# A change to a kernel

A Trainium2 kernel in raw Bass. Each change is traced through the code before it is run; then its result is given, and at the end why.

## The inputs

From the reference program:

~~~python
D_MODEL = 2048
BATCH = 1
SEQ = 256
DEPTH = 2
POOL_WIDTH = D_MODEL // 2
POOL_WINDOWS = (2, 4, 8, 16)
POOL_GROUP = POOL_WIDTH // len(POOL_WINDOWS)
HEAD_DIM = 128
N_HEADS = (D_MODEL - POOL_WIDTH) // HEAD_DIM
N_KV = 2
GROUP_SIZE = N_HEADS // N_KV
ATT_WIDTH = N_HEADS * HEAD_DIM
KV_WIDTH = N_KV * HEAD_DIM
CMP_LEN = 32
CMP_STRIDE = 16
SLC_LEN = 64
SLC_TOPK = 16
WIN = 512
Q_BLOCK = 128
SLC_Q_CHUNK = 32
D_FF = -(-8 * D_MODEL // (3 * 256)) * 256
IN_COLS = POOL_WIDTH + ATT_WIDTH + 6 * KV_WIDTH + 3 * N_HEADS
NORM_EPS = 1e-6
NEG_INF = -1e30
FORCE_BONUS = 1e3
kernel_name = "hymba_pool_nsa_alibi_adaln_block"
_drawn_inputs = setup_inputs
def setup_inputs(seed: int = 0) -> dict:
    key = jax.random.key(seed)
    ks = jax.random.split(key, 17)
    f32 = jnp.float32
    nrm = lambda k, shape, s: jax.random.normal(k, shape, f32) * s
    L = DEPTH
    return {
        "x": nrm(ks[0], (BATCH, SEQ, D_MODEL), 1.0),
        "c": nrm(ks[1], (BATCH, D_MODEL), 1.0),
        "w_ada": nrm(ks[2], (L, D_MODEL, 6 * D_MODEL), 0.5 * D_MODEL ** -0.5),
        "b_ada": nrm(ks[3], (L, 6 * D_MODEL), 0.02),
        "norm_g": 1.0 + nrm(ks[4], (L, 2, D_MODEL), 0.05),
        "w_in": nrm(ks[5], (L, D_MODEL, IN_COLS), D_MODEL ** -0.5),
        "q_gain": 1.0 + nrm(ks[6], (L, HEAD_DIM), 0.05),
        "k_gain": 1.0 + nrm(ks[7], (L, 3, HEAD_DIM), 0.05),
        "pe_cmp": nrm(ks[8], (L, 2, CMP_LEN, HEAD_DIM), 0.5),
        "w_cmp1": nrm(ks[9], (L, 2, CMP_LEN * HEAD_DIM, HEAD_DIM), (CMP_LEN * HEAD_DIM) ** -0.5),
        "w_cmp2": nrm(ks[10], (L, 2, HEAD_DIM, HEAD_DIM), HEAD_DIM ** -0.5),
        "w_pool": nrm(ks[11], (L, len(POOL_WINDOWS), POOL_GROUP, POOL_GROUP), POOL_GROUP ** -0.5),
        "pool_scale": 1.0 + nrm(ks[12], (L, POOL_WIDTH), 0.05),
        "w_out": nrm(ks[13], (L, D_MODEL, D_MODEL), D_MODEL ** -0.5),
        "w_gate_up": nrm(ks[14], (L, D_MODEL, 2 * D_FF), D_MODEL ** -0.5),
        "w_down": nrm(ks[15], (L, D_FF, D_MODEL), D_FF ** -0.5),
    }
def setup_inputs(seed=0):
    import zlib
    import numpy as np
    out = dict(_drawn_inputs(seed))
    spreads = {}
    factors = {'q_gain': 8.0, 'k_gain': 8.0, 'pool_scale': 4.175}
    for name, (base, spread) in spreads.items():
        noise = np.random.default_rng([zlib.crc32(name.encode()), seed]).standard_normal(out[name].shape)
        drawn = base * np.exp(spread * noise) if base else spread * noise
        out[name] = __import__('jax').numpy.asarray(drawn.astype(out[name].dtype))
    for name, factor in factors.items():
        out[name] = (out[name] * factor).astype(out[name].dtype)
    return out
~~~

## The kernel

This version passes the check below. Parts that the changes do not touch are left out, as marked.

~~~python
from collections import namedtuple
from contextlib import ExitStack
import numpy as np
import concourse.bass as bass
from concourse import mybir
ALU = mybir.AluOpType
ACT = mybir.ActivationFunctionType
F32 = mybir.dt.float32
F32R = mybir.dt.float32r
I32 = mybir.dt.int32
X = mybir.AxisListType.X
P = 128
D, T, DEPTH = 2048, 256, 2
# ... lines 14 to 32 left out
T_U0, T_POOL, T_PASS2, T_MLP = 26, (32, 37), 44, 52
# ... lines 34 to 37 left out
PARTS = 3
LAST_KT = FF // P - PARTS * PART_KT
PART_UP, LAST_UP = PART_KT // 2, LAST_KT // 2
PART_G, LAST_G = PART_KT // 4, LAST_KT // 4
PART_TILES = 4 * PART_UP + 4 * PART_G
LAST_TILES = 4 * LAST_UP + 4 * LAST_G
TILES = T_MLP + PARTS * PART_TILES + LAST_TILES
# ... lines 45 to 54 left out
C_KV, C_Q, C_U, C_PASS1, C_PASS2, C_MLP = 0, 2, 4, 6, 10, 14
PART_CHUNKS = PART_UP + 4
CHUNKS = C_MLP + PARTS * PART_CHUNKS + LAST_UP + 4
assert CHUNKS % 2 == 0 and PART_CHUNKS % 2 == 0
STEP_PERIODS = (25, 26, 27, 28, 29, 30, 31, 33, 34, 35, 36, 38, 39, 40, 41, 42, 43, 44)
NSTEP = 16
SIDE, MID = 0, 1
POOLED_AT = (30, 31, 35, 36)
# ... lines 63 to 73 stand in the diff
    i = h - h0
    if i < 8 and (h0 or layer):
        return 2 * h0 + (i - 3 if i < 4 else i + 1)
    return 2 * h - 6
def ordered(events):
    return {name: i for i, (_, _, name) in enumerate(sorted(events, key=lambda e: e[:2]))}
S_USE = ordered(
# ... lines 81 to 91 stand in the diff
       (28, MID, "q 1")]
    + [(STEP_PERIODS[n + 1], SIDE, f"probs {n}") for n in range(NSTEP)]
    + [(MIX_AT[i], MID, f"mix {i}") for i in range(4)]
    + [(50 + j, 0, f"norm2 {j}") for j in range(0, 8, 2)])
B_USE = ordered(
    [(-9 + j, 0, f"norm1 {j}") for j in range(1, 8, 2)]
    + [(11, SIDE, "kv 0"), (14, SIDE, "kv 1"), (16, SIDE, "kv 2"), (23, SIDE, "q 0")]
    + [(STEP_PERIODS[4 * u + 2], SIDE, f"heads {u}") for u in range(4)]
# ... lines 100 to 121 left out
ADA_GROUPS = ada_groups()
ADA = ada_order()
GROUP = 8
# ... lines 125 to 138 stand in the diff
    sums, q = {}, FIRST_HALVES
    for layer, room, groups in stages:
        end = q + groups * GROUP
# ... lines 142 to 149 left out
ADA_SUMS = ada_schedule()
# ... lines 151 to 159 left out
    last, out = {}, []
# ... lines 161 to 173 left out
        n, before = last.get(s, (0, None))
        out.append((s, n, before))
        last[s] = (n + 1, q)
# ... lines 177 to 232 left out
        self.layer = self.part = None
# ... lines 234 to 240 left out
    def __init__(self, sem, per_layer, per_part=0, start=0):
        self.sem, self.per_layer, self.per_part, self.start = sem, per_layer, per_part, start
    def at(self, here, n):
        return here.value(n + self.start, self.per_layer, self.per_part)
class Bank:
    def __init__(self, tile, full, free):
        self.tile, self.full, self.free = tile, full, free
def build(nc, x_in, x_turned, stream, w_ada, vec, vec_all, c_row, const, gate_row, out):
    ctx = ExitStack()
    with ctx:
        def sb(name, shape, dt=F32):
            return ctx.enter_context(nc.sbuf_tensor(name, shape, dt))
# ... lines 253 to 262 left out
        gate = sb("gate", [P, D])
# ... lines 264 to 267 left out
        bufa = sb("bufa", [P, 2, 512])
        bufb = sb("bufb", [P, 2, 512])
# ... lines 270 to 298 left out
        ps = [ctx.enter_context(nc.psum_tensor(f"ps{b}", [P, 512], F32)) for b in range(8)]
        a_uses, b_uses = A_MLP + PARTS * 3 + 2, B_MLP + PARTS * 3 + 2
        bank_s = Bank(ps[4], count("s_full", len(S_USE)), count("s_free", len(S_USE), 0, 1))
        bank_m = Bank(ps[7], count("m_full", len(M_USE)), count("m_free", len(M_USE), 0, 1))
# ... lines 303 to 316 left out
        chunk_free = [count(f"chunk_free{b}", CHUNKS // 2, PART_CHUNKS // 2, 1) for b in range(4)]
# ... lines 318 to 339 left out
        def chunk_bank(c, tok):
            return 2 * (c % 2) + tok
# ... lines 342 to 359 left out
        def _(sp):
# ... lines 361 to 364 left out
            def load(n):
                s, cols = n % 4, tile_cols(n % TILES)
# ... lines 367 to 370 left out
                elif n % TILES == T_CMP2 + 4:
                    sp.wait_ge(bank_m.full.sem, n // TILES * len(M_USE) + M_USE["cmp out"] + 1)
                elif n >= 4:
                    sp.wait_ge(raw_free[s].sem, n // 4)
                sp.dma_start(raw[s][:, 0:cols], flat[n, :, 0:cols]).then_inc(raw_landed[s].sem, 16)
            def spread_gate(layer, n):
                i = 2 * layer + n
                sp.wait_ge(bank_m.free.sem, layer * len(M_USE) + M_USE[f"gate {n}"] + 2)
# ... lines 379 to 384 left out
                sp.dma_start(gate[:], gate_row[i:i + 1].partition_broadcast(P)).then_inc(gate_landed.sem, 16)
# ... lines 386 to 405 left out
        def _(pool):
# ... lines 407 to 418 left out
            for layer in range(DEPTH):
                here.layer = layer
                for t in range(TILES):
# ... lines 422 to 424 left out
                    if layer == 0 and t == 38:
                        pool.wait_ge(bank_s.full.sem, bank_s.full.at(here, S_USE["pooled 3"] + 1))
                    if layer == 0 and t == 43:
                        pool.wait_ge(bank_s.full.sem, bank_s.full.at(here, S_USE[f"scores {NSTEP - 1}"] + 1))
# ... lines 429 to 433 left out
                    if layer == 0 and t in X_AT:
                        n = X_AT.index(t)
                        cols = slice(n * 512, (n + 1) * 512)
# ... lines 437 to 439 left out
                    for q in ADA_SUMS.get((layer, t), ()):
                        if ADA_NEXT.get(q) is not None:
                            load_ada(ADA_NEXT[q])
        @block.tensor
        def _(pe):
            here = Place()
            def chunk(c):
                out = []
                for tok in range(TOKS):
# ... lines 449 to 456 stand in the diff
                bank, free, value = banks[tok]
                if first and a == 0:
                    pe.wait_ge(free, value)
# ... lines 460 to 513 left out
            def first_pair(which, t, chunks):
                meet, split = meeting(here.layer, which)[0], 8 * (which - 1)
                for tok in range(TOKS):
                    for i in range(2):
                        for a in range(2):
                            if tok == 0:
                                split_ready(t + i, a)
                            if i == 0:
# ... lines 522 to 528 left out
                                s, cols = (half_of(t) + a) % 4, slice(tok * P, (tok + 1) * P)
# ... lines 530 to 577 left out
            def norm_turn(which, j):
                bank, uses = (bank_a, A_USE) if j % 2 == 0 else (bank_b, B_USE)
                pe.wait_ge(bank.free.sem, bank.free.at(here, uses[f"norm{which} {j}"]))
# ... lines 581 to 593 left out
            def early_turn(layer, which, j):
                bank, uses = (bank_a, A_USE) if j == 0 else (bank_b, B_USE)
# ... lines 596 to 603 left out
            def norm(which, t0, chunks):
                split = 8 * (which - 1)
                first_pair(which, t0, chunks)
                for g in range(4):
                    for i, banks in enumerate(chunks):
                        if g == 0 and i < 2:
                            continue
                        t = t0 + len(chunks) * g + i
                        if g < 3 and i < 2:
                            norm_turn(which, 2 * g + 2 + i)
                        if t == 11 and which == 1:
                            kv_turn(0)
                        tile(t, banks, h_rows(g), g == 0, g == 3, None, split + 2 * g if i == 0 else None)
# ... lines 617 to 724 left out
            def cmp_scores(g):
# ... lines 726 to 730 left out
                else:
                    pe.wait_ge(bank_s.free.sem, bank_s.free.at(here, S_USE["q 1"] + 1))
# ... lines 733 to 737 left out
                mm.then_inc(bank_m.full.sem, 1)
            def scores(n):
                u, g, q, h, nk = step_of(n)
                pe.wait_ge(bank_s.free.sem, bank_s.free.at(here, S_USE[f"scores {n}"]))
# ... lines 742 to 754 left out
            def cmp_probs_turn(u):
                g, q = u // TOKS, u % TOKS
                pe.wait_ge(bank_s.free.sem, bank_s.free.at(here, S_USE[f"cmp probs {u}"]))
# ... lines 758 to 760 left out
            def head_out(n):
# ... lines 762 to 773 left out
                if r == REP - 1:
                    pe.wait_ge(bank_s.free.sem, bank_s.free.at(here, S_USE[f"cmp probs {u}"] + 1))
# ... lines 776 to 787 left out
            def pooled(i):
                pe.wait_ge(bank_s.free.sem, bank_s.free.at(here, S_USE[f"pooled {i}"]))
                t = T_POOL[i // 2]
                loaded(t)
                for tok in range(TOKS):
                    b = chunk_bank(C_U + i // 2, tok)
                    pe.wait_ge(chunk_free[b].sem, chunk_free[b].at(here, (C_U + i // 2) // 2 + 1))
# ... lines 795 to 805 left out
            def mix(i):
                pe.wait_ge(bank_a.free.sem, bank_a.free.at(here, A_USE[f"mix {i}"]))
                pe.wait_ge(bank_s.free.sem, bank_s.free.at(here, S_USE[f"pooled {i}"] + 1))
# ... lines 809 to 814 left out
            def gate_turn(t):
# ... lines 816 to 819 left out
                pe.wait_ge(bank_m.free.sem, bank_m.free.at(here, M_USE[f"gate {n}"]))
                pe.transpose(bank_m.tile[0:KT, 0:P], gate_col[:], ident).then_inc(bank_m.full.sem, 1)
# ... lines 822 to 843 left out
            def mlp_part(o, ups, groups, last=False):
                t0, c0 = T_MLP + o * PART_TILES, C_MLP + o * PART_CHUNKS
                def use(k):
# ... lines 847 to 849 left out
                def turn(k):
                    pe.wait_ge(bank_of(k).free.sem, bank_of(k).free.at(here, use(k)))
                    for tok in range(TOKS):
                        b = chunk_bank(c0 + k, tok)
                        pe.wait_ge(chunk_free[b].sem, chunk_free[b].at(here, (c0 + k) // 2 + 1))
                    for i in range(2):
                        for tok in range(TOKS):
                            at = (i * TOKS + tok) * P
                            src = tok * 256 + i * P
                            mm = pe.transpose(bank_of(k).tile[:, at:at + P], bufb[:, k % 2, src:src + P], ident)
                    mm.then_inc(bank_of(k).full.sem, 1)
                def middle(m):
                    for k in turned_at(o, ups, m):
# ... lines 863 to 870 stand in the diff
                    if n == 0:
                        for k in (2 * g, 2 * g + 1):
                            pe.wait_ge(bank_of(k).free.sem, bank_of(k).free.at(here, use(k) + 1))
                    tile(t0 + m, chunk(c0 + ups + n), a_rows(g), g == 0, g == groups - 1, lambda m=m: middle(m))
                if last:
                    last_pair(TILES - 2, chunk(c0 + ups + 3), (a_rows(0), a_rows(1)),
                              (here.layer + 1, 1) if here.layer < DEPTH - 1 else None)
            pe.sem_inc(gemm_done.sem, 8)
            for b in range(4):
                pe.sem_inc(chunk_free[b].sem, 1)
            for bank in (bank_s, bank_m, bank_a, bank_b):
                pe.sem_inc(bank.free.sem, 1)
            pe.sem_inc(bank_b.full.sem, 4)
            pe.sem_inc(bank_b.free.sem, 4)
            for s in range(4):
                pe.sem_inc(raw_free[s].sem, T_Q0[0] // 4)
            pe.wait_ge(ones_ready.sem, 1)
            pe.wait_ge(c_landed.sem, 32)
            for i in range(4):
                pe.matmul(ps[i][:], pooledT[0:1, 0, 0:P], (bufa, bufb)[i // 2][0:1, i % 2, :], start=True, stop=True)\
                    .then_inc(c_spread.sem, 1)
            pe.wait_ge(first_landed.sem, 16)
# ... lines 893 to 899 stand in the diff
                else:
                    norm(1, T_KV, chunks)
                for i, t in enumerate((*T_Q0, *T_Q1)):
# ... lines 903 to 959 left out
        def _(act):
            here = Place()
            def split_hi(t, a):
                h = half_of(t) + a
                if a == 0:
                    act.wait_ge(raw_landed[t % 4].sem, raw_landed[t % 4].at(here, 16 * (t // 4 + 1)))
                if here.layer or h >= UNSPLIT + 4:
                    act.wait_ge(gemm_done.sem, gemm_done.at(here, freed(here.layer, h) if here.part is None else 2 * h - 6))
                act.activation(whi[h % 4][:].rearrange("p k c -> p (k c)"),
                               raw[t % 4][:, a * 1024:(a + 1) * 1024], ACT.Copy).then_inc(hi_ready.sem, 1)
            def chunk_done(t, tok):
                act.wait_ge(gemm_done.sem, gemm_done.at(here, 2 * half_of(t) + 2 + tok + 1))
# ... lines 972 to 975 left out
            def copy_chunk(t, c, dst, squares=None):
                for tok in range(TOKS):
# ... lines 978 to 980 left out
                    act.activation(dst(tok), ps[chunk_bank(c, tok)][:], ACT.Copy)\
                        .then_inc(chunk_free[chunk_bank(c, tok)].sem, 1)
            def copy_selected():
                for tok in range(TOKS):
# ... lines 985 to 988 left out
                    act.activation(val[:, tok, 0, :], bank[:, 256:512], ACT.Copy)\
                        .then_inc(chunk_free[chunk_bank(C_KV + 1, tok)].sem, 1)
            def copy_window():
                for tok, bank in enumerate((bank_s, bank_m)):
                    chunk_done(11, tok)
                    b = chunk_bank(C_KV + 1, tok)
                    act.wait_ge(chunk_free[b].sem, chunk_free[b].at(here, (C_KV + 1) // 2 + 1))
                    act.sem_inc(bank.full.sem, 1)
# ... lines 997 to 999 left out
            def take(bank, use, dst, src, scale=1.0):
                act.wait_ge(bank.full.sem, bank.full.at(here, use + 1))
                act.activation(dst, src, ACT.Copy, scale=scale).then_inc(bank.free.sem, 1)
            def norm(which, t0):
                meet, old = meeting(here.layer, which)
# ... lines 1005 to 1014 stand in the diff
                def stage(j):
                    stage_block(j, 0)
                    stage_block(j, 1).then_inc(norm_staged.sem, 1)
                def modulate(j, i, src, cols):
                    k = 2 * j + i
                    return act.activation(bufa[:, j % 2, i * T + cols.start:i * T + cols.stop],
                                          src[:, i * T + cols.start:i * T + cols.stop],
# ... lines 1022 to 1039 left out
                split_hi(t0 + 1, 0)
                square(squares + 1, 3, 1, updated + 2, old)
                split_hi(t0 + 1, 1)
                act.wait_ge(rs_of_block.sem, 2 * meet + 2)
                for j in range(2):
                    stage_block(j, 1).then_inc(norm_staged.sem, 1)
                for j in range(8):
                    bank, uses = bank_uses[j % 2]
                    use = uses[f"norm{which} {j}"]
# ... lines 1049 to 1056 stand in the diff
                    modulate(j, 0, bank.tile, cols)
                    modulate(j, 1, bank.tile, cols).then_inc(bank.free.sem, 1)
                    act.wait_ge(bank.free.sem, bank.free.at(here, use + 1))
# ... lines 1060 to 1067 stand in the diff
            def first_norm():
                act.wait_ge(turned_landed.sem, 16)
                for i in range(8):
                    if i >= 2:
                        act.wait_ge(squares_summed.sem, i - 1)
                    act.activation(bufb[:, i % 2, :], xT[:, 2 * i:2 * i + 2, :].rearrange("p k t -> p (k t)"),
# ... lines 1074 to 1085 left out
                act.sem_inc(norm_staged.sem, 8)
                act.sem_inc(hi_ready.sem, UNSPLIT)
# ... lines 1088 to 1099 left out
            def exp(n):
                u, g, q, h, nk = step_of(n)
                act.wait_ge(bank_s.free.sem, bank_s.free.at(here, S_USE[f"scores {n}"] + 1))
# ... lines 1103 to 1124 left out
            def mixed(i):
                act.wait_ge(bank_a.full.sem, bank_a.full.at(here, A_USE[f"mix {i}"] + 1))
                if i % 2 == 1:
                    act.sem_inc(raw_free[T_POOL[i // 2] % 4].sem, 1)
# ... lines 1129 to 1133 left out
            def period(t, nxt):
# ... lines 1135 to 1145 left out
                if t == 15:
                    act.wait_ge(bank_s.full.sem, bank_s.full.at(here, S_USE["logits"] + 1))
                    act.sem_inc(raw_free[T_GL % 4].sem, 1)
# ... lines 1149 to 1152 left out
                if t == 17:
                    act.wait_ge(bank_s.full.sem, bank_s.full.at(here, S_USE["gates turned"] + 1))
# ... lines 1155 to 1158 left out
                if t == 20:
                    copy_chunk(T_Q0[3], C_Q, lambda tok: bufb[:, tok, :],
                               lambda tok: qT[:, tok, 4:8].rearrange("p h t -> p (h t)"))
                    if here.layer == 0:
                        act.sem_inc(raw_free[T_Q0[3] % 4].sem, 1)
                if t == 22:
                    act.wait_ge(bank_m.full.sem, bank_m.full.at(here, M_USE["hidden"] + 1))
                    act.sem_inc(raw_free[T_CMP1[3] % 4].sem, 1)
                    take(bank_m, M_USE["hidden"], uc[:, 0:2 * P], bank_m.tile[:, 0:2 * P])
                if t == 23:
                    act.wait_ge(bank_m.full.sem, bank_m.full.at(here, M_USE["hidden turned"] + 1))
# ... lines 1170 to 1176 left out
                if t == 26:
                    copy_chunk(25, C_Q + 1, lambda tok: bufb[:, tok, :], lambda tok: uc[:, tok * 512:(tok + 1) * 512])
                    if here.layer == 0:
                        act.sem_inc(raw_free[T_Q1[3] % 4].sem, 1)
# ... lines 1181 to 1230 left out
            def take_cmp():
                act.wait_ge(bank_m.full.sem, bank_m.full.at(here, M_USE["cmp out"] + 1))
                act.sem_inc(raw_free[T_CMP2 % 4].sem, 1)
# ... lines 1234 to 1237 left out
                act.activation(vcmp[0:CMP_ROWS].rearrange("p g d -> p (g d)"), bank_m.tile[0:CMP_ROWS, 256:512],
                               ACT.Copy)\
                    .then_inc(bank_m.free.sem, 1)
            def take_cmp_probs(u):
                act.wait_ge(bank_s.full.sem, bank_s.full.at(here, S_USE[f"cmp probs {u}"] + 1))
# ... lines 1243 to 1251 left out
            def take_queries(g, banks):
                for tok, (bank, uses) in enumerate(banks):
                    take(bank, uses[f"q {g}"], qT[:, tok, REP * g:REP * (g + 1), :],
                         bank.tile[:].rearrange("p (r t) -> p r t", r=REP), qgs[:, 0:1])
            def mlp_part(o, ups, groups, last):
                t0, c0 = T_MLP + o * PART_TILES, C_MLP + o * PART_CHUNKS
                tiles = 4 * (ups + groups)
                def silu(k):
                    if k == 0 and o > 0:
                        act.wait_ge(x_updated.sem, x_updated.at(here, 16 + 8 * o))
                    for tok in range(TOKS):
# ... lines 1263 to 1278 stand in the diff
                    if last and m == tiles - 2:
                        split_hi(t0 + m + 1, 0)
                        split_hi(t0 + m + 1, 1)
                    if last and m >= 4 * ups and (m - 4 * ups) % groups == 0 and 0 <= n:
                        for tok in range(TOKS):
                            square(8 + 2 * n + tok, n, tok, 16 + 8 * o + 2 * n + tok + 1)
                    if not (last and m == tiles - 2):
                        split_hi(t0 + m + 1, 0)
                        split_hi(t0 + m + 1, 1)
# ... lines 1288 to 1293 left out
            for i in range(4):
                act.wait_ge(c_spread.sem, i + 1)
                act.activation(cond[:, i * 512:(i + 1) * 512], ps[i][:], ACT.Silu).then_inc(cond_ready.sem, 1)
# ... lines 1297 to 1313 left out
        def _(dve):
# ... lines 1315 to 1319 left out
            def split_lo(t, a):
                h = half_of(t) + a
                dve.wait_ge(hi_ready.sem, hi_ready.at(here, h + 1))
                dve.tensor_tensor(wlo[h % 4][:].rearrange("p k c -> p (k c)"),
                                  raw[t % 4][:, a * 1024:(a + 1) * 1024],
                                  whi[h % 4][:].rearrange("p k c -> p (k c)").bitcast(F32), ALU.subtract)\
                    .then_inc(lo_ready.sem, 1)
            def ada_sums(halves):
                for q in halves:
                    layer, vec, f, a, group, place = ADA[q]
                    g = ADA_GROUPS[group]
                    s, n, _ = ADA_SLOT[q]
                    dve.wait_ge((ada_first if q < FIRST_HALVES else ada_landed)[s].sem, 16 * (n + 1))
                    if vec in (G1, G2):
                        n_gate = 2 * layer + (vec == G2)
                        if n_gate and f == 0 and a == 1:
                            before = divmod(n_gate - 1, 2)
                            dve.wait_ge(bank_m.full.sem, before[0] * len(M_USE) + M_USE[f"gate {before[1]}"] + 1)
                        whole = gate_col[:, f:f + 1]
                    else:
                        which = (SH1, SC1, SH2, SC2).index(vec)
                        whole = mod[:, which, f:f + 1]
                    b = (layer * 6 + vec) * KT + f
                    half = group % 2 * 4 + place % g.n
                    start, total = half_sum[:, half:half + 1], whole
                    if a == 0:
                        start, total = nv[:, b:b + 1], start
                    if q >= g.n:
                        dve.wait_ge(ada_summed.sem, q - g.n + 1)
                    dve.tensor_tensor_reduce(ada_buf[s], ada_buf[s], cond[:, a * ADA_K:(a + 1) * ADA_K], 1.0, start,
                                             ALU.mult, ALU.add, total).then_inc(ada_summed.sem, 1)
                    if place < 2 * g.n - 1:
                        continue
                    first = g.first
                    if vec in (SC1, SC2):
                        b = NV_GAIN + (layer * 2 + (vec == SC2)) * KT + first
                        cols = mod[:, which, first:f + 1]
                        dve.wait_ge(ada_summed.sem, q + 1)
                        dve.scalar_tensor_tensor(cols, cols, 1.0, nv[:, b:b + g.n], ALU.add, ALU.mult)\
                            .then_inc(scale_ready.sem, 1)
            def rstd(v, width, done=None):
# ... lines 1361 to 1365 left out
                dve.tensor_scalar(v, v, 1.0 / width, EPS, ALU.mult, ALU.add).then_inc(dve_step.sem, 1)
                dve.wait_ge(dve_step.sem, step())
                inverse_root(v, y, e, done)
            def row_root(v, y, e, done):
# ... lines 1370 to 1378 left out
                dve.scalar_tensor_tensor(v, e, 5.0 / ROOT_STEP ** 4, y, ALU.add, ALU.mult).then_inc(done.sem, 1)
# ... lines 1380 to 1395 left out
            def last_times(tok, t, c, place):
# ... lines 1397 to 1400 left out
                dve.tensor_tensor(product[tok], ps[b][:], gate[:, 1536:2048], ALU.mult)\
                    .then_inc(chunk_free[b].sem, 1)
            def last_plus(tok, c, place):
                b = chunk_bank(c, tok)
                dve.wait_ge(chunk_free[b].sem, chunk_free[b].at(place, c // 2 + 1))
# ... lines 1406 to 1408 left out
                dve.tensor_tensor(xs, xs, product[tok], ALU.add).then_inc(x_updated.sem, 1)
            def norm(which, t0):
                meet, old = meeting(here.layer, which)
# ... lines 1412 to 1421 stand in the diff
                                             part_mean[:, tok:tok + 1], ALU.mult, ALU.add).then_inc(dve_step.sem, 1)
                    dve.wait_ge(dve_step.sem, step())
                    row_root(rs[:, tok:tok + 1], root[:, tok:tok + 1], root_err[:, tok:tok + 1], rs_of_block)
                def low(j, cols):
                    return dve.tensor_tensor(h_lo[:, 2 * j:2 * j + 2, cols],
                                             bufa[:, j % 2, :].rearrange("p (k t) -> p k t", k=2)[:, :, cols],
                                             h_hi[:, 2 * j:2 * j + 2, cols].bitcast(F32), ALU.subtract)
# ... lines 1429 to 1440 left out
                split_lo(t0, 0)
                split_lo(t0, 1)
                early_low(0)
                last_times(1, t, c, old)
                early_low(1)
                last_plus(1, c, old)
                split_lo(t0 + 1, 0)
# ... lines 1448 to 1466 stand in the diff
                    dve.tensor_tensor(four, four, root_row.unsqueeze(1).to_broadcast([P, 4, T]), ALU.mult)\
                        .then_inc(first_staged.sem, 1)
                def low(p):
# ... lines 1470 to 1492 left out
                dve.sem_inc(lo_ready.sem, UNSPLIT)
            def scale_heads(by, tok, rows, n):
                heads = rows.rearrange("p (n d) -> p n d", n=n)
                part = rows.shape[0]
                dve.tensor_tensor(heads, heads, by[0:part, tok, 0:n].unsqueeze(2).to_broadcast([part, n, DH]),
                                  ALU.mult).then_inc(stage_ready.sem, 1)
            def stage_rstd(c, n):
                for tok in range(TOKS):
                    b = chunk_bank(c, tok)
                    dve.wait_ge(chunk_free[b].sem, chunk_free[b].at(here, c // 2 + 1))
                rstd(ss[:, :, 0:n], DH)
            def window_keys():
                dve.wait_ge(bank_s.free.sem, bank_s.free.at(here, S_USE["kv"] + 1))
                dve.wait_ge(bank_m.free.sem, bank_m.free.at(here, M_USE["kv"] + 1))
# ... lines 1507 to 1509 left out
            def steepen(g):
                by = k_sb[:, K_UP + REP * g:K_UP + REP * (g + 1)].unsqueeze(1).to_broadcast([P, TOKS, REP])
                if g == 1:
                    dve.tensor_tensor(ss[:], ss[:], by, ALU.mult).then_inc(root_ready.sem, 1)
                    return
                dve.tensor_tensor(ss[:], ss[:], by, ALU.mult).then_inc(dve_step.sem, 1)
# ... lines 1516 to 1519 left out
            def blocks(i):
                if i == 0:
                    dve.wait_ge(bank_a.free.sem, bank_a.free.at(here, A_USE["kv 0"] + 1))
                    dve.wait_ge(bank_b.free.sem, bank_b.free.at(here, B_USE["kv 0"] + 1))
# ... lines 1524 to 1534 left out
            def sigmoid_gates():
                dve.wait_ge(bank_s.free.sem, bank_s.free.at(here, S_USE["gates turned"] + 1))
# ... lines 1537 to 1541 left out
            def silu_hidden():
# ... lines 1543 to 1553 left out
                last.then_inc(bank_m.free.sem, 1)
            def take_cmp():
                rows = pooledT[0:NC, 1, :]
                dve.wait_ge(bank_m.free.sem, bank_m.free.at(here, M_USE["cmp out"] + 1))
                rstd(ss_win[0:NC, 0, 0:KV], DH)
                scale_heads(ss_win, 0, rows, KV)
            def cmp_bias(g):
                use = M_USE[f"cmp scores {g}"]
# ... lines 1562 to 1564 left out
                dve.wait_ge(bank_m.full.sem, bank_m.full.at(here, use + 1))
                dve.tensor_tensor(scored, bank_m.tile[:, 0:n].rearrange("p (q r c) -> p q r c", q=TOKS, r=REP),
                                  far.unsqueeze(2).to_broadcast([P, TOKS, REP, NC]), ALU.add)\
                    .then_inc(bank_m.free.sem, 1)
                dve.wait_ge(bank_m.free.sem, bank_m.free.at(here, use + 1))
                slopes = k_sb[:, K_DOWN + REP * g:K_DOWN + REP * (g + 1)]
                dve.tensor_tensor(scored, scored, slopes.unsqueeze(1).unsqueeze(3).to_broadcast([P, TOKS, REP, NC]),
                                  ALU.mult).then_inc(dve_step.sem, 1)
# ... lines 1573 to 1592 left out
            def bias(n):
                u, g, q, h, nk = step_of(n)
                use = S_USE[f"scores {n}"]
                if n >= 2:
                    dve.wait_ge(bank_a.full.sem, bank_a.full.at(here, A_USE[f"probs {n - 2}"] + 1))
                dve.wait_ge(bank_s.full.sem, bank_s.full.at(here, use + 1))
# ... lines 1599 to 1631 left out
            def into_x(m, t, c, n, buf):
                if m in (0, 8):
                    dve.wait_ge(gate_landed.sem, 16 * (2 * here.layer + (m == 8) + 1))
                if here.layer == 0 and m < 4:
                    if m % 2 == 0:
                        dve.wait_ge(ada_summed.sem, X_FREE[m // 2])
                    for tok in range(TOKS):
                        b = chunk_bank(c, tok)
                        dve.wait_ge(gemm_done.sem, gemm_done.at(here, 2 * half_of(t) + 2 + tok + 1))
                        dve.tensor_tensor(x[:, tok, n * 512:(n + 1) * 512], ps[b][:], gate[:, n * 512:(n + 1) * 512],
                                          ALU.mult).then_inc(chunk_free[b].sem, 1)
                    for tok in range(TOKS):
                        b = chunk_bank(c, tok)
                        dve.wait_ge(chunk_free[b].sem, chunk_free[b].at(here, c // 2 + 1))
                    dve.sem_inc(x_updated.sem, 2)
                    return
                for tok in range(TOKS):
# ... lines 1649 to 1652 left out
                    dve.tensor_tensor(buf[:, tok, :], ps[b][:], gate[:, n * 512:(n + 1) * 512], ALU.mult)\
                        .then_inc(chunk_free[b].sem, 1)
                for tok in range(TOKS):
                    b = chunk_bank(c, tok)
                    dve.wait_ge(chunk_free[b].sem, chunk_free[b].at(here, c // 2 + 1))
# ... lines 1658 to 1716 left out
            def mlp_part(o, ups, groups, last):
                t0, c0 = T_MLP + o * PART_TILES, C_MLP + o * PART_CHUNKS
                tiles = 4 * (ups + groups)
                def times_up(k):
                    if k >= 2:
                        bank, base = (bank_a, A_MLP) if k % 2 == 0 else (bank_b, B_MLP)
                        dve.wait_ge(bank.full.sem, bank.full.at(here, base + 3 * o + (k - 2) // 2 + 1))
# ... lines 1724 to 1729 stand in the diff
                def rows(k):
                    bank = bank_a if k % 2 == 0 else bank_b
                    dve.wait_ge(ff_hi.sem, ff_hi.at(here, 6 * o + k + 1))
                    hi = a_hi[:, 2 * k:2 * k + 2, :].rearrange("p k t -> p (k t)").bitcast(F32)
                    dve.tensor_tensor(a_lo[:, 2 * k:2 * k + 2, :].rearrange("p k t -> p (k t)"), bank.tile[:],
# ... lines 1735 to 1741 stand in the diff
                    if last and m == tiles - 2:
                        split_lo(t0 + m + 1, 0)
                        split_lo(t0 + m + 1, 1)
                    if m >= 4 * ups and g == 0 and n >= 1:
                        down(n - 1)
                    if not (last and m == tiles - 2):
                        split_lo(t0 + m + 1, 0)
                        split_lo(t0 + m + 1, 1)
                    for k in turned_at(o, ups, m):
# ... lines 1751 to 1779 left out
def layer_stream(w_in, w_cmp1, w_cmp2, w_pool, w_out, w_gate_up, w_down, pool_m):
# ... lines 1781 to 1785 left out
    def chunk(w, first, kts):
        for g in range(0, len(kts), 4):
            put(w, kts[g:g + 4], np.arange(first, first + COLS))
    def in_turn(first_chunks):
        for g in range(4):
            for w, cols in first_chunks:
                put(w, every[4 * g:4 * g + 4], cols)
# ... lines 1793 to 1806 left out
    for kts in ([0, 1, 2, 3, 8, 9, 10, 11], [4, 5, 6, 7, 12, 13, 14, 15]):
        for n in range(4):
            chunk(w_out, n * COLS, kts)
    for part in range(PARTS + 1):
        ups = PART_UP if part < PARTS else LAST_UP
        first = part * PART_KT
# ... lines 1813 to 1820 stand in the diff
        for n in range(4):
            chunk(w_down, n * COLS, list(range(first, first + 2 * ups)))
    assert next(place, None) is None
    return out
def kernel(x, c, w_ada, b_ada, norm_g, w_in, q_gain, k_gain, pe_cmp, w_cmp1, w_cmp2, w_pool, pool_scale,
           w_out, w_gate_up, w_down):
    import concourse.bacc as bacc
    from concourse.bass_utils import run_bass_kernel_spmd
    f = {k: np.ascontiguousarray(v) for k, v in dict(
        x=x, c=c, w_ada=w_ada, b_ada=b_ada, norm_g=norm_g, w_in=w_in, q_gain=q_gain, k_gain=k_gain,
        pe_cmp=pe_cmp, w_cmp1=w_cmp1, w_cmp2=w_cmp2, w_pool=w_pool, pool_scale=pool_scale, w_out=w_out,
        w_gate_up=w_gate_up, w_down=w_down).items()}
# ... lines 1833 to 1854 left out
~~~

## The check

Each version is built for the chip and then run in the instruction-level simulator with its race detector on. The run must end, and the outputs must be finite and agree with the reference within bounds. A version can fail by a data race, a semaphore race, a deadlock, NaN or inf, wrong values, a read of memory that it has not written, or a refusal by the build. The simulator fills memory that was never written with NaN and refuses most reads of bytes that still belong to an earlier tile.

## Change 1, to the kernel above

~~~diff
--- before.py
+++ after.py
@@ -63,11 +63,11 @@
 MIX_AT = (31, 33, 36, 38)
 GATE_AT = (35, T_MLP + 23)
 def done_before(o, ups, m):
-    if o == 0 and m in (4, 7):
-        return [0] if m == 7 else []
+    if o == 0 and m < 16:
+        return {10: [0], 11: [1], 13: [2]}.get(m, [])
     return [m // 4 - 1] if m % 4 == 0 and 1 <= m // 4 <= ups else []
 def turned_at(o, ups, m):
-    return [] if o == 0 and m == 7 else [0, 1] if o == 0 and m == 8 else done_before(o, ups, m)
+    return {12: [0, 1], 13: [2]}.get(m, []) if o == 0 and m < 16 else done_before(o, ups, m)
 MEETS = ((0, 2), (1, 1), (1, 2))
 def freed(layer, h):
     h0 = half_of(T_MLP) if h >= half_of(T_MLP) else 0
@@ -81,11 +81,11 @@
     [(0, 0, "kv"), (13, 0, "logits"), (15, MID, "gates turned"), (28, MID, "q 1")]
     + [(STEP_PERIODS[n], SIDE, f"scores {n}") for n in range(NSTEP)]
     + [(STEP_PERIODS[4 * u + 4], MID, f"cmp probs {u}") for u in range(4)]
-    + [(POOLED_AT[i], MID, f"pooled {i}") for i in range(4)])
+    + [(POOLED_AT[i], MID, f"pooled {i}") for i in range(4)] + [(T_MLP, SIDE, "up 2")])
 M_USE = ordered(
     [(0, 0, "kv"), (14, 0, "hidden"), (23, SIDE, "hidden turned"), (25, MID, "cmp out"),
      (27, MID, "cmp scores 0"), (29, MID, "cmp scores 1")]
-    + [(GATE_AT[n], MID, f"gate {n}") for n in range(2)])
+    + [(GATE_AT[n], MID, f"gate {n}") for n in range(2)] + [(T_MLP, SIDE, "up 2")])
 A_USE = ordered(
     [(-9 + j, 0, f"norm1 {j}") for j in range(0, 8, 2)]
     + [(11, SIDE, "kv 0"), (14, SIDE, "kv 1"), (16, SIDE, "kv 2"), (23, SIDE, "q 0"), (27, SIDE, "kcmp"),
@@ -125,14 +125,14 @@
 FIRST_HALVES = 8 * GROUP
 assert len(ADA) == 2 * 6 * KT * DEPTH
 ATT_SPLIT = [t for t in range(10, T_MLP) if t not in DIRECT]
-ROOM = ({10: 3, 11: 2, 12: 5, 15: 5, 17: 4, 18: 4, 20: 2, 22: 2, 25: 2, 26: 4, 27: 2, 28: 3, 29: 4, 30: 3,
-         31: 4, 33: 4, 34: 3, 35: 3, 36: 5, 38: 2, 39: 4, 40: 2, 41: 3, 42: 2, 43: 3, 44: 1, 45: 2, 47: 2, 49: 2} |
-        {T_MLP + j: n for j, n in ((1, 2), (2, 1), (3, 2), (4, 2), (5, 2))},
+ROOM = ({10: 3, 11: 2, 12: 5, 15: 5, 17: 4, 18: 4, 20: 2, 22: 2, 25: 2, 26: 4, 27: 1, 28: 2, 29: 4, 30: 3,
+         31: 4, 33: 3, 34: 3, 35: 3, 36: 4, 38: 1, 39: 4, 40: 2, 41: 3, 42: 2, 43: 3, 44: 1, 45: 2, 47: 2, 49: 2} |
+        {T_MLP + j: n for j, n in ((0, 1), (1, 1), (2, 2), (3, 2), (4, 1), (5, 2), (6, 2), (7, 2), (8, 1))},
         {4: 1, 5: 2, 6: 1, 7: 2, 8: 1, 9: 2, 10: 2, 11: 1, 12: 2, 15: 2, 17: 1, 18: 1, 20: 1, 22: 2, 23: 1, 26: 1, 27: 2,
          28: 2, 29: 2, 30: 2, 31: 1})
 def ada_schedule():
     mlp = T_MLP + PART_TILES
-    stages = [(0, ROOM[0], 12), (0, {t: 2 for t in range(T_MLP + 7, mlp)}, 4),
+    stages = [(0, ROOM[0], 12), (0, {t: 2 for t in range(T_MLP + 10, mlp)}, 4),
               (0, {t: 1 + ((t - mlp) % 3 == 2 or t - mlp in (3, 6, 9, 12)) for t in range(mlp, TILES - 2)}, 16),
               (1, ROOM[1], 4),
               (1, {T_MLP + j: 2 - (j >= 7 and j % 2) for j in range(3, PART_TILES)}, 4)]
@@ -449,8 +449,8 @@
                     b = chunk_bank(c, tok)
                     out.append((ps[b], chunk_free[b].sem, chunk_free[b].at(here, c // 2)))
                 return out
-            def window_chunk():
-                return [(bank.tile, bank.free.sem, bank.free.at(here, uses["kv"]))
+            def window_chunk(use):
+                return [(bank.tile, bank.free.sem, bank.free.at(here, uses[use]))
                         for bank, uses in ((bank_s, S_USE), (bank_m, M_USE))]
             def block_of(t, banks, rows, first, last, a, tok, within=None):
                 s = (half_of(t) + a) % 4
@@ -863,8 +863,8 @@
                         turn(k)
                     gate_turn(t0 + here.value(m, 0, PART_TILES))
                 if o == 0:
-                    norm(2, t0, (chunk(c0), chunk(c0 + 1)))
-                for m in range(8 if o == 0 else 0, 4 * ups):
+                    norm(2, t0, (chunk(c0), chunk(c0 + 1), window_chunk("up 2")))
+                for m in range(12 if o == 0 else 0, 4 * ups):
                     tile(t0 + m, chunk(c0 + m // 4), h_rows(m % 4), m % 4 == 0, m % 4 == 3, lambda m=m: middle(m))
                 for m in range(4 * ups, 4 * ups + (3 if last else 4) * groups):
                     n, g = divmod(m - 4 * ups, groups)
@@ -893,7 +893,7 @@
             pe.wait_ge(cond_ready.sem, 4)
             for layer in range(DEPTH):
                 here.layer = layer
-                chunks = (chunk(C_KV), chunk(C_KV + 1), window_chunk())
+                chunks = (chunk(C_KV), chunk(C_KV + 1), window_chunk("kv"))
                 if layer == 0:
                     first_squares()
                     first_chunks(chunks)
@@ -1005,10 +1005,7 @@
                 squares = 6 if which == 2 else 14
                 updated = 14 if which == 2 else 16 + 8 * PARTS + 6
                 bank_uses = ((bank_a, A_USE), (bank_b, B_USE))
-                if which == 2:
-                    after = {j: (j,) for j in range(3, 8)}
-                else:
-                    after = {1: (2,), 2: (3,), 3: (4, 5), 4: (6,), 5: (7, 8), 6: (9,), 7: (10,)}
+                after = {1: (2,), 2: (3,), 3: (4, 5), 4: (6,), 5: (7, 8), 6: (9,), 7: (10,)}
                 def stage_block(j, tok):
                     return act.activation(bufb[:, j % 2, tok * 256:(tok + 1) * 256],
                                           x[:, tok, j * 256:(j + 1) * 256], ACT.Copy, scale=rs[:, tok:tok + 1])
@@ -1049,8 +1046,6 @@
                     cols = slice(P, T) if j < 2 else slice(0, T)
                     if j % 2 == 0:
                         act.wait_ge(scale_ready.sem, mod_groups(here.layer, which, j))
-                    if which == 2 and j == 2:
-                        split_hi(t0 + 2, 0)
                     if j >= 2:
                         act.wait_ge(h_ready.sem, h_ready.at(here, 8 * (which - 1) + j - 1))
                     act.wait_ge(bank.full.sem, bank.full.at(here, use + 1))
@@ -1060,8 +1055,6 @@
                     high(j, cols).then_inc(norm_hi.sem, 1)
                     if j + 2 < 8:
                         stage(j + 2)
-                    if which == 2 and j == 2:
-                        split_hi(t0 + 2, 1)
                     for t in after.get(j, ()):
                         split_hi(t0 + t, 0)
                         split_hi(t0 + t, 1)
@@ -1263,16 +1256,19 @@
                         if k >= 2:
                             b = chunk_bank(c0 + k, tok)
                             act.wait_ge(chunk_free[b].sem, chunk_free[b].at(here, (c0 + k - 2) // 2 + 1))
-                        chunk_done(t0 + (6 if o == 0 and k == 0 else 4 * k + 3), tok)
-                        act.activation(bufa[:, k % 2, tok * 256:(tok + 1) * 256],
-                                       ps[chunk_bank(c0 + k, tok)][:, 0:256], ACT.Silu)\
+                        chunk_done(t0 + (9 + k if o == 0 and k < 3 else 4 * k + 3), tok)
+                        bank = ps[chunk_bank(c0 + k, tok)]
+                        if o == 0 and k == 2:
+                            bank = (bank_s, bank_m)[tok].tile
+                            act.sem_inc((bank_s, bank_m)[tok].full.sem, 1)
+                        act.activation(bufa[:, k % 2, tok * 256:(tok + 1) * 256], bank[:, 0:256], ACT.Silu)\
                             .then_inc(silu_done.sem, 1)
                 def rows(k):
                     bank, base = (bank_a, A_MLP) if k % 2 == 0 else (bank_b, B_MLP)
                     act.wait_ge(bank.full.sem, bank.full.at(here, base + 3 * o + k // 2 + 1))
                     act.activation(a_hi[:, 2 * k:2 * k + 2, :].rearrange("p k t -> p (k t)"), bank.tile[:],
                                    ACT.Copy).then_inc(ff_hi.sem, 1)
-                for m in range(7 if o == 0 else 0, tiles - 1 if last else tiles):
+                for m in range(10 if o == 0 else 0, tiles - 1 if last else tiles):
                     for k in done_before(o, ups, m):
                         silu(k)
                     n = (m - 4 * ups) // groups - 1
@@ -1412,10 +1408,7 @@
                 squares = 6 if which == 2 else 14
                 t, c = (T_PASS2 + 7, C_PASS2 + 3) if which == 2 else (TILES - 1, CHUNKS - 1)
                 part_mean = f8[:, 0:TOKS]
-                if which == 2:
-                    after = {j: (j,) for j in range(3, 8)}
-                else:
-                    after = {1: (2,), 2: (3,), 3: (4, 5), 4: (6,), 5: (7, 8), 6: (9,), 7: (10,)}
+                after = {1: (2,), 2: (3,), 3: (4, 5), 4: (6,), 5: (7, 8), 6: (9,), 7: (10,)}
                 def root_of(tok):
                     dve.wait_ge(squared.sem, squared.at(old, squares + tok + 1))
                     dve.scalar_tensor_tensor(rs[:, tok:tok + 1], ssq[:, tok, 3:4], ROOT_GROWN / D,
@@ -1448,19 +1441,15 @@
                 root_of(1)
                 split_lo(t0 + 1, 1)
                 for j in range(8):
-                    if which == 2 and j == 2:
-                        split_lo(t0 + 2, 0)
+                    if j < 2:
+                        ada_sums(ADA_SUMS.get((here.layer, t0 + j), ()))
                     dve.wait_ge(norm_hi.sem, norm_hi.at(here, 8 * (which - 1) + j + 1))
                     low(j, slice(P, T) if j < 2 else slice(0, T)).then_inc(h_ready.sem, 1)
-                    if which == 2 and j == 2:
-                        split_lo(t0 + 2, 1)
                     for n in after.get(j, ()):
                         split_lo(t0 + n, 0)
                         split_lo(t0 + n, 1)
-                        if which == 1 and n < 10:
+                        if n < 10:
                             ada_sums(ADA_SUMS.get((here.layer, t0 + n), ()))
-                    if which == 2 and j < 7:
-                        ada_sums(ADA_SUMS.get((here.layer, t0 + j), ()))
             def first_norm():
                 def staged(g):
                     four = xT[:, 4 * g:4 * g + 4, :]
@@ -1724,6 +1713,14 @@
                     for tok in range(TOKS):
                         dve.wait_ge(silu_done.sem, silu_done.at(here, 12 * o + 2 * k + tok + 1))
                         b = chunk_bank(c0 + k, tok)
+                        if o == 0 and k == 2:
+                            bank, use = ((bank_s, S_USE), (bank_m, M_USE))[tok]
+                            dve.tensor_tensor(bufb[:, 0, tok * 256:(tok + 1) * 256],
+                                              bufa[:, 0, tok * 256:(tok + 1) * 256], bank.tile[:, 256:512],
+                                              ALU.mult).then_inc(bank.free.sem, 1)
+                            dve.wait_ge(bank.free.sem, bank.free.at(here, use["up 2"] + 1))
+                            dve.sem_inc(chunk_free[b].sem, 1)
+                            continue
                         dve.tensor_tensor(bufb[:, k % 2, tok * 256:(tok + 1) * 256],
                                           bufa[:, k % 2, tok * 256:(tok + 1) * 256], ps[b][:, 256:512],
                                           ALU.mult).then_inc(chunk_free[b].sem, 1)
@@ -1735,7 +1732,7 @@
                                       hi, ALU.subtract).then_inc(bank.free.sem, 1)
                 def down(n):
                     into_x(8 + 4 * o + n, t0 + 4 * ups + groups * (n + 1) - 1, c0 + ups + n, n, bufa)
-                for m in range(7 if o == 0 else 0, tiles - 1 if last else tiles):
+                for m in range(10 if o == 0 else 0, tiles - 1 if last else tiles):
                     for k in done_before(o, ups, m):
                         times_up(k)
                     n, g = divmod(m - 4 * ups, groups)
@@ -1813,8 +1810,8 @@
         pairs = [np.concatenate([np.arange(f, f + FCH), np.arange(FF + f, FF + f + FCH)])
                  for f in range(first * P, first * P + ups * FCH, FCH)]
         if part == 0:
-            in_turn([(w_gate_up, cols) for cols in pairs[:2]])
-            pairs = pairs[2:]
+            in_turn([(w_gate_up, cols) for cols in pairs[:3]])
+            pairs = pairs[3:]
         for cols in pairs:
             for g in range(4):
                 put(w_gate_up, every[4 * g:4 * g + 4], cols)
~~~

### Trace

1. Hunks in order.
- `done_before`/`turned_at`: part 0 takes silu 0, 1, 2 at m = 10, 11, 13 and turns [0, 1] at 12, [2] at 13.
- `S_USE`/`M_USE`: a use "up 2" each at T_MLP, on banks ps[4] and ps[7].
- `ROOM[0]` and the second stage of `ada_schedule`: sums move later, and the second stage starts at T_MLP+10 instead of T_MLP+7.
- `window_chunk(use)`: takes a use name.
- PE `mlp_part`: `norm(2, ...)` with three chunks, tile loop from 12.
- ACT `norm`: one `after` table; the split of t0+2 inside j = 2 is removed.
- ACT `silu`: k = 2 reads bank_s/bank_m and increments `full`.
- DVE `norm`: same `after`; ada sums placed at t0+0, t0+1 and n = 2..9.
- DVE `times_up`: k = 2 reads the window banks, frees them, and increments `chunk_free` by hand.
- ACT and DVE loops start at m = 10.
- `layer_stream`: three pairs in turn.

2. Sizes. FF = 22*256 = 5632, so FF/P = 44. The forms `12 * o` for silu_done and `3 * o` for the A uses give PART_UP = 6, so PART_KT = 12, PART_G = 3, PART_TILES = 36. LAST_KT = 44 - 36 = 8, LAST_UP = 4, matching `PARTS * 3 + 2`.

3. Does the tile order match the stream? `in_turn(pairs[:3])` puts, per g, chunks 0, 1, 2. PE runs `t = t0 + len(chunks) * g + i`, tiles 0 to 11. Chunk k ends at tile 9+k, and `chunk_done(t0 + (9 + k ...))` names exactly that. Chunk 3 is then tiles 12 to 15, with `chunk_done(4*3+3 = 15)`. They agree.

4. Splits. ACT splits tiles 0 and 1, then by `after` tiles 2 to 10, then m+1 from m = 10, which is tile 11. DVE follows the same table. `freed` for i in 4..7 gives 2*h0+i+1, which is the first pair's tok-0 four halves plus i-3 more; tile 2 is split after j = 1, when both blocks of h for the first pair exist. Later halves use 2h-6. No tile is skipped.

5. Could the window banks clash? M_USE becomes kv 0, hidden 1, hidden turned 2, cmp out 3, cmp scores 4 and 5, gate 0 6, up 2 7, gate 1 8. PE's first write waits `bank.free.at(here, uses[use])`, value 7+1 = 8. DVE's product frees to 9, and gate 1 waits 8+1 = 9. ACT reads columns 0:256 after `chunk_done`, and DVE reads 256:512 after `silu_done`. On bank_m, ACT's `full` increment comes after gemm_done of tile 11 and before gate 1's. Ordered, so no PSUM collision of the kind the Trainium skill's PSUM page describes.

6. `chunk_free` for chunk 16 (banks 0, 1). DVE `sem_inc` brings it to the count that tile 16 (chunk 18) and `turn(2)` wait for. Could that increment overtake chunk 14's? For k = 2, `times_up` first waits `bank_a.full` from turn(0), which itself waits on chunk 14's release. Closed.

7. Does the part-0 start stall? PE tile 12 middle: turn(0), turn(1) need times_up(0), (1), at DVE m = 10 and 11. DVE m = 12: split_lo(13), rows(0), rows(1). DVE m = 13: times_up(2) needs silu(2) (tile 11 done) and turn(0) done. PE tile 13 middle: turn(2) needs rows(0) and times_up(2). None of these needs tile 13 complete, so this stretch moves.

8. Ada, first stage. ROOM[0] before T_MLP summed to 87; the five reductions (27, 28, 33, 36, 38) give 82. The MLP entries 1+1+2+2+1+2+2+2+1 = 14, total 96 = 12*GROUP. The last entry is T_MLP+8, run under `after[5] = (7, 8)`, before DVE waits on norm_hi of j = 6. ACT's `scale_ready` wait at j = 6 therefore can be met. `X_FREE` is compared with `ada_summed` in into_x m = 0 and 2; its derivation is left out, so nothing is concluded there.

9. Ada, second stage: `(0, {t: 2 for t in range(T_MLP + 10, mlp)}, 4)`. Four groups are 32 halves, two per tile, so 16 tiles: m = 10 to 25. Before, it was m = 7 to 22. What do those halves hold? Layer 0 has 6*16*2 = 192 halves, 24 groups: 8 first, 12 in ROOM, 4 here. Norm 1 needs SH1 and SC1 (8), gate 0 at 35 and norm 2 at 52 need G1, SH2, SC2 (12), which leaves G2. `ada_order` is left out, but these counts fit only this need order.

10. Who needs G2? `GATE_AT = (35, T_MLP + 23)` is unchanged, and PE's `middle(23)` calls `gate_turn`, which does `pe.transpose(bank_m.tile[0:KT, 0:P], gate_col[:], ident)` over all 16 columns. The old stage ended at m = 22, one tile before. Layer 1 checks the same deadline: j = 3..6 give 8, and j = 7..22 give 8*1+8*2 = 24, total 32 at exactly m = 22. In layer 0 the new stage has only 28 halves by the end of m = 23; the last four come at m = 24 and 25.

11. Can DVE reach m = 24 and 25 while PE stands at the gate turn? DVE at m = 24 first runs done_before = [5]: `times_up(5)` waits silu(5), which waits `chunk_done(t0 + 23)`, the end of tile 23. PE is inside tile 23. Suppose instead the turn came after tile 23's matmuls: DVE then goes on to split_lo(25) and `rows(5)`, as turned_at(24) = [5]. `rows(5)` waits ff_hi, from ACT's rows(5), which waits bank_b.full from `turn(5)` in PE's middle(24). PE has not reached that either. The printed body through the turned_at loop has no ada_sums, so the m = 24 sums come after these waits.

12. The wait itself is in `gate_turn`'s left-out lines 816 to 819. A transpose of gate_col has to be held until ada_summed covers G2, since DVE writes `whole = gate_col[:, f:f + 1]`. With that wait the cycle is: PE gate 1 waits for sums at m = 24 and 25; DVE waits for tile 23 or turn(5); PE issues those only after gate 1. Without it the transpose would read gate_col before the sums at m = 24 and 25, with wrong values; the left-out lines decide between these, and the matching deadlines of step 10 point to a wait.

13. Weighing: the new window-bank uses, counters, splits and stream order close. The ada shift by three tiles does not: G2 of layer 0 finishes at T_MLP+25, past the gate turn at T_MLP+23. Forecast: PE stalls in layer 0's tile T_MLP+23, DVE and ACT stall behind it, and the run does not end. A read of gate_col before its last sums is the lesser possibility.

Verdict before the run: it deadlocks (chance of passing: 6 in 100).

### Result

The version deadlocked.

~~~text
DeadlockException: Deadlock detected!
simulate(): machine quiescent with 11 timeline(s) still parked — deadlock:
  Core 0: PE waits for DVE, DVE waits for ACT, ACT waits for PE.
  Core 0: PE is stuck at I-3766 (EventSemaphore, just before kernel.py:821): ada_summed (Sem180) is 188 and must be >= 192. DVE I-20232 (ISA, kernel.py:1345) would add 1, but comes 7 instructions after I-17157, where DVE is stuck; 195 more instructions would add to it.
  Core 0: DVE is stuck at I-17157 (TensorTensor, kernel.py:1724): silu_done (Sem174) is 10 and must be >= 11. ACT I-13595 (Activation, kernel.py:1264) would add 1, but comes 2 instructions after I-13592, where ACT is stuck; 77 more instructions would add to it.
  Core 0: ACT is stuck at I-13592 (Activation, kernel.py:1002): m_full (Sem102) is 8 and must be >= 9. PE I-3767 (Matmult, kernel.py:821) would add 1, but comes 1 instruction after I-3766, where PE is stuck; 9 more instructions would add to it.
  Core 0: SP is stuck at I-219 (DMACopy, kernel.py:375): raw_free3 (Sem115) is
~~~

## Trying a fix

Steps 10 to 12 found it: PE holds gate 1 until `ada_summed` is 192, DVE has given 188 and stands in `times_up(5)` (`silu_done` 10 of 11), and ACT waits for `m_full` 9. All 32 halves must fit into T_MLP+10 to T_MLP+22.

~~~diff
--- before.py
+++ after.py
@@ -133,5 +133,5 @@
 def ada_schedule():
     mlp = T_MLP + PART_TILES
-    stages = [(0, ROOM[0], 12), (0, {t: 2 for t in range(T_MLP + 10, mlp)}, 4),
+    stages = [(0, ROOM[0], 12), (0, {t: 2 + (t < T_MLP + 16) for t in range(T_MLP + 10, mlp)}, 4),
               (0, {t: 1 + ((t - mlp) % 3 == 2 or t - mlp in (3, 6, 9, 12)) for t in range(mlp, TILES - 2)}, 16),
               (1, ROOM[1], 4),
~~~

Three halves in each of tiles 10 to 15 and two in each of 16 to 22 make 18 + 14 = 32, so the count reaches 192 before DVE meets `times_up(5)`. No half runs in an earlier tile than in the passing kernel, where 18 were done by tile 15 too. The left-out slot code is likely indifferent to three per tile. A second fault past tile 23, or in layer 1, could still show. Chance of passing: 86 in 100.

The patched version passed the check.

The run confirms that ending the second stage at `T_MLP + 22` frees gate 1, and no second fault showed; nothing was run on a chip. It cures the fault and gives up only the even two sums per tile. "All 32 halves must fit into T_MLP+10 to T_MLP+22" is too strict: DVE had done tile 23's sums when it stalled. Layer 1's stage already ends at tile 22. The slot remark guessed at left-out lines.

## Why change 1 failed

The rule is that sums which a gate waits for have to come ahead of every DVE instruction that this gate must release. It follows from program order on PE, ACT and DVE together with the semaphore waits between them. Before the change, a start at `T_MLP + 7` with two sums per tile protected these lines: the stage ended one tile before the gate. A chip would hang as well; the Trainium skill's page on debugging hangs names unsatisfiable semaphore waits as a cause.

The trace in hindsight. Steps 9 to 11 decided it by their counts and by the place of the last four sums. Step 11 follows `silu(5)` only to `chunk_done(t0 + 23)`; the message shows ACT parked earlier, on the gate's transpose, which the trace did not foresee. With ACT held there, DVE would stay at `times_up(5)` in step 11's supposed case too, so its remark that DVE then goes on to `split_lo(25)` and `rows(5)` does not hold; the ring closes either way. Step 12 inferred the wait in left-out `gate_turn` lines; the message confirms it, so the alternative on `gate_col` falls away, and the patched version has no such fault reported. Step 11's remark on where DVE's sums stand also rested partly on left-out lines.

To carry over. When a change moves per-tile work later, sum the schedule up to each fixed consumer point, here `GATE_AT`, and check that the remainder does not sit behind instructions which that consumer must release.
